# A change to a kernel

A Trainium2 kernel in raw Bass. Each change is traced through the code before it is run; then its result is given, and at the end why.

## The inputs

From the reference program:

~~~python
D_MODEL = 1024
BATCH = 1
SEQ = 256
DEPTH = 2
N_A_LAYERS = DEPTH // 2
N_B_LAYERS = DEPTH - N_A_LAYERS
EPS = 1e-6
D_FF = 2816
FFN_RES = 0.5
HGRN_HEADS = 8
HGRN_EXPAND = 128
HGRN_F_DIM = HGRN_HEADS * HGRN_EXPAND
HGRN_V_HEAD = D_MODEL // HGRN_HEADS
HGRN_CHUNK = 64
HGRN_IN_DIM = 2 * HGRN_F_DIM + 2 * D_MODEL
DIFF_HEADS = 8
DIFF_HEAD_DIM = D_MODEL // (2 * DIFF_HEADS)
DIFF_V_DIM = 2 * DIFF_HEAD_DIM
DIFF_Q_DIM = 2 * DIFF_HEADS * DIFF_HEAD_DIM
DIFF_KV_DIM = 2 * DIFF_HEADS * DIFF_HEAD_DIM + DIFF_HEADS * DIFF_V_DIM
Q_BLOCK = 128
N_BUCKETS = 32
MAX_DISTANCE = 128
kernel_name = "yoco_hgrn2_diffattn_macaron"
_drawn_inputs = setup_inputs
def setup_inputs(seed: int = 0) -> dict:
    key = jax.random.key(seed)
    ks = jax.random.split(key, 16)
    f32 = jnp.float32
    def nrm(k, shape, fan_in):
        return jax.random.normal(k, shape, f32) * fan_in ** -0.5
    def gain(k, shape):
        return 1.0 + 0.02 * jax.random.normal(k, shape, f32)
    return {
        "x": jax.random.normal(ks[0], (BATCH, SEQ, D_MODEL), f32),
        "norm_w": gain(ks[1], (DEPTH, 3, D_MODEL)),
        "ffn_w_in": nrm(ks[2], (DEPTH, 2, D_MODEL, 2 * D_FF), D_MODEL),
        "ffn_w_out": nrm(ks[3], (DEPTH, 2, D_FF, D_MODEL), D_FF),
        "hgrn_w_in": nrm(ks[4], (N_A_LAYERS, D_MODEL, HGRN_IN_DIM), D_MODEL),
        "hgrn_lower_bounds": 0.1 * jax.random.normal(ks[5], (DEPTH, HGRN_F_DIM), f32),
        "hgrn_gnorm_w": gain(ks[6], (N_A_LAYERS, HGRN_V_HEAD)),
        "hgrn_w_out": nrm(ks[7], (N_A_LAYERS, D_MODEL, D_MODEL), D_MODEL),
        "kv_norm_w": gain(ks[8], (D_MODEL,)),
        "w_kv": nrm(ks[9], (D_MODEL, DIFF_KV_DIM), D_MODEL),
        "rel_bias": 0.5 * jax.random.normal(ks[10], (N_BUCKETS, DIFF_HEADS), f32),
        "diff_w_q": nrm(ks[11], (N_B_LAYERS, D_MODEL, DIFF_Q_DIM), D_MODEL),
        "diff_lambda": 0.1 * jax.random.normal(ks[12], (N_B_LAYERS, 4, DIFF_HEAD_DIM), f32),
        "diff_subln_w": gain(ks[13], (N_B_LAYERS, DIFF_V_DIM)),
        "diff_w_out": nrm(ks[14], (N_B_LAYERS, D_MODEL, D_MODEL), D_MODEL),
        "final_norm_w": gain(ks[15], (D_MODEL,)),
    }
def setup_inputs(seed=0):
    import zlib
    import numpy as np
    out = dict(_drawn_inputs(seed))
    spreads = {}
    factors = {'hgrn_lower_bounds': 6.85,
     'hgrn_gnorm_w': 4.164,
     'kv_norm_w': 4.4,
     'diff_subln_w': 5.939,
     'final_norm_w': 2.862}
    for name, (base, spread) in spreads.items():
        noise = np.random.default_rng([zlib.crc32(name.encode()), seed]).standard_normal(out[name].shape)
        drawn = base * np.exp(spread * noise) if base else spread * noise
        out[name] = __import__('jax').numpy.asarray(drawn.astype(out[name].dtype))
    for name, factor in factors.items():
        out[name] = (out[name] * factor).astype(out[name].dtype)
    return out
~~~

## The kernel

This version passes the check below. Parts that the changes do not touch are left out, as marked.

~~~python
import math
import concourse.bass as bass
import numpy as np
from concourse import mybir
from concourse.alu_op_type import AluOpType as ALU
F32 = mybir.dt.float32
F32R = mybir.dt.float32r
U32 = mybir.dt.uint32
ACT = mybir.ActivationFunctionType
AX_X = mybir.AxisListType.X
ds = bass.ds
P = 128
EPS = 1e-6
MASKED = -3.0e38
CHUNK = 64
N_BUCKETS = 32
MAX_DISTANCE = 128
RING = 4
LOTS = 8
def shape_constants(T):
    ident = np.eye(P, dtype=np.float32)
# ... lines 22 to 30 left out
    onehot = (np.arange(N_BUCKETS)[:, None] == bucket[None, :]).astype(np.float32)
    return {"c_ident": ident, "c_causal": causal, "c_resets": np.ascontiguousarray(resets),
            "c_onehot": onehot}
def trunk(nc, x, norm_w, ffn_w_in, ffn_w_out, hgrn_w_in, hgrn_lower_bounds, hgrn_gnorm_w,
          hgrn_w_out, kv_norm_w, w_kv, rel_bias, diff_w_q, diff_lambda, diff_subln_w,
          diff_w_out, final_norm_w, c_ident, c_causal, c_resets, c_onehot, out):
    _, T, D = x.shape
    F = ffn_w_out.shape[2]
    H = rel_bias.shape[1]
    KD, KF, TB = D // P, F // P, T // P
    NP_IN = F // 256
    NP_OUT = D // 256
    HP = H // 2
    DH = diff_lambda.shape[2]
    LAMBDA_INIT = 0.8 - 0.6 * math.exp(-0.3 * 1)
    assert T == 256 and D == 1024 and KF == 22 and H == 8 and DH == 64
    WHOLE = [(0, 4), (4, 4)]
# ... lines 48 to 57 left out
    S_DOUT = S_DIFF + 4
    S_FFN4 = S_DOUT + NP_OUT
    S_END = S_FFN4 + FFN_SLABS
    FFNS = [(S_FFN1, 0), (S_FFN2, 1), (S_FFN3, 2), (S_FFN4, 3)]
    W_NORM = {0: 0, 1: KD, 2: 2 * KD, 3: 3 * KD, 4: 4 * KD, 5: 5 * KD, 6: 7 * KD}
    W_KV = 6 * KD
    W_LB = 8 * KD
# ... lines 65 to 70 stand in the diff
        where = at[0] if offset is None else offset
        if offset is None:
            at[0] += -(-size // 32) * 32
        return nc.alloc_sbuf_tensor_at(name, list(shape), dt, offset=where), where
    raw, _ = place("raw", [P, LOTS, 4, 256], F32)
    w_hi, _ = place("w_hi", [P, RING, 8, 256], F32R)
    w_lo, _ = place("w_lo", [P, RING, 8, 256], F32R)
    x_hi, _ = place("x_hi", [P, KD, T], F32R)
    x_lo, _ = place("x_lo", [P, KD, T], F32R)
    h_hi, at_hhi = place("h_hi", [P, KF, T], F32R)
    h_lo, at_hlo = place("h_lo", [P, KF, T], F32R)
    resid, _ = place("resid", [P, KD, T], F32)
    k_T, at_w = place("k_T", [P, 2 * HP, T], F32)
    v_all, _ = place("v_all", [P, TB, D], F32)
    kx_hi, at_z = place("kx_hi", [P, KD, T], F32R)
    kx_lo, _ = place("kx_lo", [P, KD, T], F32R)
    rstd_b, _ = place("rstd_b", [P, T], F32)
    ident, _ = place("ident", [P, P], F32)
    ones, _ = place("ones", [P, P], F32)
# ... lines 90 to 94 left out
    cols, _ = place("cols", [P, NCOL], F32)
    small, _ = place("small", [P, 64], F32)
    assert at[0] <= 229344, at[0]
    m_sq, r_col = small[:, 0:2], small[:, 2:4]
    neg_half = small[:, 4:8]
    lb, om_lb = small[:, 8:16], small[:, 16:24]
    lam4, neg_lam = small[:, 24:28], small[:, 28:29]
    o_ss, o_ms, o_rs = small[:, 32:36], small[:, 36:40], small[:, 40:44]
    neg_mx, p_sum, p_rcp, p_rl = (small[:, a:a + 4] for a in (44, 48, 52, 56))
    sub_w = small[:, 60:61]
    AX_, AY_ = at_hhi + 4 * KD * T, at_hlo + 4 * KD * T
    B2 = 4 * 512
    def scratch(name, shape, offset):
        return place(name, shape, F32, offset)[0]
    x_rows = scratch("x_rows", [P, TB, D], at_z)
    vec_rows = scratch("vec_rows", [P, P], at_z + 8192)
    lam_rows = scratch("lam_rows", [P, 4, DH], at_z + 8704)
    onehot = scratch("onehot", [N_BUCKETS, T], at_z + 9728)
    table = scratch("table", [N_BUCKETS, H], at_z + 10752)
    bias_rows = scratch("bias_rows", [H, T + P], at_z + 10784)
# ... lines 115 to 117 left out
    hv = scratch("hv", [P, TB, 256], at_w + 512 + B2)
    hgate = scratch("hgate", [P, TB, 256], at_w + 512 + 2 * B2)
    kd_rows = scratch("kd_rows", [P, TB, 2, P], at_w + 512 + 3 * B2)
    a_T = scratch("a_T", [P, 2, TB, P], at_w + 512 + 4 * B2)
# ... lines 122 to 127 left out
    o_sb = scratch("o_sb", [P, TB, 2, P], AY_ + 4 * B2)
    o_sq = scratch("o_sq", [P, TB, 2, P], AY_ + 5 * B2)
    bias = scratch("bias", [P, H, T], at_z)
# ... lines 131 to 136 left out
    y_rows = scratch("y_rows", [P, TB, D], at_z)
    y_w = scratch("y_w", [P, KD, T], at_w)
    banks = [nc.alloc_psum_tensor(f"bank{b}", [P, 512], F32) for b in range(8)]
    bias_dram = nc.dram_tensor("bias_scratch", [H, T + P], F32, kind="Internal")
    bias_wide = nc.dram_tensor("bias_wide", [P, H * (T + P)], F32, kind="Internal")
    def sem(name):
        return nc.alloc_semaphore(name)
# ... lines 144 to 150 stand in the diff
    brow_done, brow_ready, bias_stored, bias_widened, bias_landed = (
# ... lines 152 to 157 stand in the diff
    sumsq_step, stat_done, ms_ready, rstd_ready, diag_ready, rb_done, rb_ready = (
        sem("sumsq_step"), sem("stat_done"), sem("ms_ready"), sem("rstd_ready"), sem("diag_ready"),
        sem("rb_done"), sem("rb_ready"))
    gate_scaled, silu_ready, hid_ready, hidh_ready, hidl_ready = (
        sem("gate_scaled"), sem("silu_ready"), sem("hid_ready"), sem("hidh_ready"), sem("hidl_ready"))
    fr_ready, fsig_ready, f_ready, lg_ready, bc_ready, d_ready, k_ready = (
        sem("fr_ready"), sem("fsig_ready"), sem("f_ready"), sem("lg_ready"), sem("bc_ready"), sem("d_ready"), sem("k_ready"))
    qr_ready, qsig_ready, q_ready = sem("qr_ready"), sem("qsig_ready"), sem("q_ready")
    e_ready, ki_ready, kqd_ready = sem("e_ready"), sem("ki_ready"), sem("kqd_ready")
    coreA_done, kdr_ready, aT_ready, coreB_done, st_ready = (
        sem("coreA_done"), sem("kdr_ready"), sem("aT_ready"), sem("coreB_done"), sem("st_ready"))
    hv_ready, gsig_ready, hgate_ready = sem("hv_ready"), sem("gsig_ready"), sem("hgate_ready")
    o_done, o_ready, osq_ready, oss_ready, oms_ready, ors_ready, on_step = (
        sem("o_done"), sem("o_ready"), sem("osq_ready"), sem("oss_ready"), sem("oms_ready"), sem("ors_ready"), sem("on_step"))
    oT_done, oh_ready, ol_ready = sem("oT_done"), sem("oh_ready"), sem("ol_ready")
    kv_ready, qT_ready = sem("kv_ready"), sem("qT_ready")
    sc_done, sc_ready, nmx_ready, exp_ready, rcp_ready, rl_ready, pa_ready, pr_ready, pT_done, pT_ready = (
        sem("sc_done"), sem("sc_ready"), sem("nmx_ready"), sem("exp_ready"), sem("rcp_ready"), sem("rl_ready"),
        sem("pa_ready"), sem("pr_ready"), sem("pT_done"), sem("pT_ready"))
    yw_ready, y_turned, y_ready, y_stored = sem("yw_ready"), sem("y_turned"), sem("y_ready"), sem("y_stored")
# ... lines 178 to 185 left out
    def _(sp):
        def lot(s, i, b, src):
            m = 2 * s + b
            kc = src.shape[1]
            if m >= LOTS:
                sp.wait_ge(lo_split, m - LOTS + 1 + 8 * i)
            sp.dma_start(raw[:, m % LOTS, 0:kc, :], src).then_inc(lot_landed[m % LOTS], 16)
        def slab(s, i, w, k_first, lots, col):
            for b, (k0, kc) in enumerate(lots):
                lot(s, i, b, w[:, k_first + k0:k_first + k0 + kc, ds(col, 256)])
        def ffn(base, l, j):
# ... lines 197 to 205 left out
                start = 2
            loops = (NP_IN - start) // 2
            with sp.Fori(0, loops) as i:
                pair(base + 2 * start, i, i * 512 + start * 256)
                pair(base + 2 * start + 2, i, i * 512 + (start + 1) * 256)
            if start + 2 * loops < NP_IN:
                pair(base + 2 * NP_IN - 2, 0, (NP_IN - 1) * 256)
            with sp.Fori(0, NP_OUT) as i:
                for q, (k_first, lots) in enumerate(QUARTERS):
                    slab(base + 2 * NP_IN + q, i, wout, k_first, lots, i * 256)
        for half in range(2):
# ... lines 217 to 222 stand in the diff
            for q, col in enumerate((D, 0, 2 * D, 3 * D)):
                slab(S_HGRN + 4 * hp + q, 0, wh, 0, WHOLE, col + hp * 256)
        who = hgrn_w_out[0].rearrange("(k p) n -> p k n", p=P)
        for dp in range(NP_OUT):
            slab(S_HOUT + dp, 0, who, 0, WHOLE, dp * 256)
        ffn(S_FFN2, 0, 1)
        wkv = w_kv.rearrange("(k p) n -> p k n", p=P)
        with sp.Fori(0, 2) as i:
            for q in range(4):
                slab(S_KV + q, i, wkv, 0, WHOLE, i * D + q * 256)
# ... lines 233 to 240 left out
        for j in range(4):
            tb, half = divmod(j, 2)
            sp.wait_ge(y_ready, j + 1)
            sp.dma_start(out[0, tb * P:(tb + 1) * P, half * 512:(half + 1) * 512],
                         y_rows[:, tb, half * 512:(half + 1) * 512]).then_inc(y_stored, 16)
        sp.wait_ge(y_stored, 64)
    @block.tensor
    def _(pe):
        mm = nc.tensor.matmul
        def three(o, whi, wlo, xhi, xlo, first, last):
            mm(o, whi, xhi, start=first, stop=False)
            mm(o, whi, xlo, start=False, stop=False)
            return mm(o, wlo, xhi, start=False, stop=last)
        def split_wait(s, i, b):
            pe.wait_ge(lo_split, 2 * s + b + 1 + 8 * i)
        def features(s, i, lots, outs, ahi, alo, k_first=0, first=True, last=True, act=None, middle=None):
            for g in range(2):
                for b, (k0, kc) in enumerate(lots):
                    if g == 0:
                        split_wait(s, i, b)
                    for k in range(k0, k0 + kc):
# ... lines 262 to 265 left out
                        ins = three(outs[g], w_hi[:, s % RING, k, wc], w_lo[:, s % RING, k, wc],
# ... lines 267 to 270 left out
            ins.then_inc(slab_used, 1)
        def tokens(s, i, bank, ahi, alo):
            for tb in range(TB):
                for b, (k0, kc) in enumerate(WHOLE):
                    if tb == 0:
                        split_wait(s, i, b)
                    for k in range(k0, k0 + kc):
                        t = slice(tb * P, (tb + 1) * P)
                        o = bank[:, tb * 256:(tb + 1) * 256]
                        mm(o, ahi[:, k, t], w_hi[:, s % RING, k, :], start=k == 0, stop=False)
                        mm(o, alo[:, k, t], w_hi[:, s % RING, k, :], start=False, stop=False)
                        ins = mm(o, ahi[:, k, t], w_lo[:, s % RING, k, :], start=False, stop=k == KD - 1)
            ins.then_inc(slab_used, 1)
# ... lines 284 to 290 stand in the diff
            ins.then_inc(stat_done, 1)
        def spread(r):
            pe.wait_ge(diag_ready, r + 1)
            mm(banks[5][:, 0:T], ones[:], diag[:], start=True, stop=True).then_inc(rb_done, 1)
        def x_chunk(r):
            return (xl_ready, lambda k: 8 * r + k + 1)
        def ffn(base, f, r_in, r_out, stats):
            def pair(s, i, p, act=None, mid=()):
                g_bank, u_bank = fh(p)
# ... lines 300 to 306 stand in the diff
                features(s + 1, i, WHOLE, two(banks[u_bank]), x_hi, x_lo)
# ... lines 308 to 313 stand in the diff
                pair(base + 6, i, 3)
            pair(base + 20, 0, 10)
            sb = base + 2 * NP_IN
            def out_pair(s, i, c, wait):
                if wait:
                    pe.wait_ge(resid_ready, 8 * r_out + c + 1 - 4 + 1 + 2 * i)
# ... lines 320 to 328 left out
        def mixer_out(base, m, r_out):
            for dp in range(NP_OUT):
                if dp >= 2:
                    pe.wait_ge(resid_ready, 8 * r_out + 2 * dp - 2)
                b = [banks[4 + (2 * dp + g) % 4][:, 0:T] for g in range(2)]
                features(base + dp, 0, WHOLE, b, h_hi, h_lo, middle=even_done,
                         act=(ol_ready, lambda k: HP * m + k // 2 + 1))
        def turn_out(m, p):
            pe.wait_ge(on_step, (2 * (p + 1) if m == 0 else 2 * HP + p + 1))
            for head in range(2):
                for tb in range(TB):
                    ins = nc.tensor.transpose(banks[5][:, head * T + tb * P:head * T + (tb + 1) * P],
# ... lines 341 to 349 stand in the diff
                ins = nc.tensor.transpose(banks[4 + c // 2][:, (c % 2) * T + tb * P:(c % 2) * T + (tb + 1) * P],
                                          x_rows[:, tb, c * P:(c + 1) * P], ident[:])
# ... lines 352 to 361 stand in the diff
            pe.wait_ge(ki_ready, i + 1)
            pe.wait_ge(hgate_ready, i + 1)
            for tb in range(TB):
                for head in range(2):
                    nc.tensor.transpose(banks[4][:, (2 * tb + head) * P:(2 * tb + head + 1) * P],
                                        kd[:, head, tb * P:(tb + 1) * P], ident[:])
            for head in range(2):
                for tb in range(TB):
                    t = slice(tb * P, (tb + 1) * P)
                    ins = mm(banks[5][:, (2 * head + tb) * P:(2 * head + tb + 1) * P], ki[:, head, t],
                             qi[:, head, t], start=True, stop=True)
            ins.then_inc(coreA_done, 1)
        def core_b(i):
            pe.wait_ge(kdr_ready, i + 1)
            pe.wait_ge(hv_ready, i + 1)
            for head in range(2):
                for c in range(3):
                    tok = slice(CHUNK * (c % 2), CHUNK * (c % 2) + CHUNK)
                    ins = mm(u_of(head, c), kd_rows[tok, c // 2, head, :],
                             hv[tok, c // 2, head * P:(head + 1) * P], start=True, stop=True)
            ins.then_inc(coreB_done, 1)
        def core_c(i):
            pe.wait_ge(aT_ready, i + 1)
            pe.wait_ge(st_ready, 6 * (i + 1))
            for tb in range(TB):
                for head in range(2):
                    lo = (2 * tb + head) * P
                    ins = mm(banks[4][:, lo:lo + P], a_T[:, head, tb, :], hv[:, tb, head * P:(head + 1) * P],
                             start=True, stop=tb == 0)
                    for c in (2 * tb, 2 * tb + 1):
                        if c:
                            rows = slice(CHUNK * (c % 2), CHUNK * (c % 2) + CHUNK)
                            ins = mm(banks[4][rows, lo:lo + P], qe[:, head, c * CHUNK:(c + 1) * CHUNK],
                                     state[:, head, c - 1, :], start=False, stop=True, skip_group_check=tb == 0)
            ins.then_inc(o_done, 1)
        def head_pair(s, i, prev, first):
            if not first:
                pe.wait_ge(fr_ready, i + prev + 1)
            features(s, i, WHOLE, two(banks[0]), x_hi, x_lo, act=x_chunk(1) if first else None)
# ... lines 401 to 440 left out
        def scores(h):
# ... lines 442 to 444 left out
            rows = slice(DH * (h % 2), DH * (h % 2) + DH)
# ... lines 446 to 456 left out
        def values(h):
# ... lines 458 to 463 left out
            mm(o0, p_T[:, h % 2, 0:P], v_all[:, 0, vc], start=True, stop=True)
            mm(o1, p_T[:, h % 2, P:2 * P], v_all[:, 0, vc], start=True, stop=False)
            ins = mm(o1, p_T[:, h % 2, 2 * P:NS], v_all[:, 1, vc], start=False, stop=True)
            if h % 2:
                ins.then_inc(o_done, 1)
        for j in range(4):
            features(S_DIFF + j, 0, WHOLE, two(banks[j]), x_hi, x_lo,
# ... lines 471 to 479 left out
        for h in range(H):
            turn_probs(h)
            if h + 2 < H:
# ... lines 483 to 489 left out
        for c in range(KD):
            pe.wait_ge(yw_ready, c + 1)
            for tb in range(TB):
                bank = banks[2 * tb + c // 4]
                ins = nc.tensor.transpose(bank[:, (c % 4) * P:(c % 4 + 1) * P], y_w[:, c, tb * P:(tb + 1) * P], ident[:])
        ins.then_inc(y_turned, 1)
        stat(6)
    @block.scalar
    def _(act):
# ... lines 499 to 509 stand in the diff
            if r == 3:
                A(kx_hi[:, ds(cc, 1), :], resid[:, ds(cc, 1), :], ACT.Copy,
                  scale=cols[:, ds(cc + W_KV, 1)]).then_inc(kxh_ready, 1)
            A(x_hi[:, ds(cc, 1), :], resid[:, ds(cc, 1), :], ACT.Copy,
              scale=cols[:, ds(cc + W_NORM[r], 1)]).then_inc(xh_ready, 1)
        def ffn(base, f, r_out):
            def pair(s, i, p, lots_g=WHOLE, lots_u=WHOLE):
                split(s + 4, i, lots_g)
                act.wait_ge(gate_scaled, NP_IN * f + p + 1 + 2 * i)
                A(gate_s[:, p % 2, :], gate_s[:, p % 2, :], ACT.Silu).then_inc(silu_ready, 1)
                split(s + 5, i, lots_u)
                act.wait_ge(hid_ready, NP_IN * f + p + 1 + 2 * i)
                A(h_hi[:, ds(2 * p + 4 * i, 2), :], gate_s[:, p % 2, :].rearrange("p (c t) -> p c t", c=2),
                  ACT.Copy).then_inc(hidh_ready, 1)
# ... lines 524 to 530 left out
            def out_pair(s, i, dp, lots4):
                for q in range(3):
                    if lots4[q]:
                        split(s + 4 + q, i, lots4[q])
                for g in range(2):
                    if r_out < 6:
                        x_high(r_out, 2 * dp + g, i, 2)
                if lots4[3]:
                    split(s + 7, i, lots4[3])
# ... lines 540 to 543 left out
        def mixer_out(base, r_out):
            for dp in range(NP_OUT):
                for g in range(2):
                    x_high(r_out, 2 * dp + g)
                split(base + dp + 4, 0, WHOLE)
        def o_square(n):
            act.wait_ge(o_ready, n)
            A(o_sq[:], o_sb[:], ACT.Square).then_inc(osq_ready, 1)
        def o_high(n, p, w):
# ... lines 553 to 575 stand in the diff
        act.wait_ge(lam_dot, 1)
        A(lam4[:, 2:4], lam4[:, 0:2], ACT.Exp).then_inc(lam_exp, 1)
        act.wait_ge(brow_ready, 1)
        act.wait_ge(brow_set, 1)
        act.dma_start(bias_dram[:, :], bias_rows[:]).then_inc(bias_stored, 16)
        ffn(S_FFN1, 0, 1)
        act.wait_ge(bias_stored, 16)
        act.dma_start(bias_wide[:, :], bias_dram.ap().rearrange("h r -> (h r)").partition_broadcast(P)
                      ).then_inc(bias_widened, 16)
        def head_pair(s, i, prev, first):
            n = i + (0 if first else prev + 1)
            split(s + 4, i, WHOLE)
            act.wait_ge(fr_ready, n + 1)
            A(fg[:], fr[:], ACT.Sigmoid).then_inc(fsig_ready, 1)
            split(s + 5, i, WHOLE)
            act.wait_ge(qr_ready, n + 1)
            A(sg[:], qr[:], ACT.Sigmoid).then_inc(qsig_ready, 1)
            act.wait_ge(f_ready, n + 1)
            A(lg[:], fg[:], ACT.Ln).then_inc(lg_ready, 1)
            act.wait_ge(d_ready, n + 1)
            A(e2[:], dm[:], ACT.Exp, scale=-1.0).then_inc(e_ready, 1)
            A(e3[:], dl[:], ACT.Exp).then_inc(e_ready, 1)
            A(e1[:], dm[:], ACT.Exp).then_inc(e_ready, 1)
            A(e0[:], bc[:], ACT.Exp).then_inc(e_ready, 1)
            split(s + 6, i, WHOLE)
            if not first:
                o_square(i + prev + 1)
            split(s + 7, i, WHOLE)
            act.wait_ge(slab_used, s + 4 + 4 * i)
            if not first:
                act.wait_ge(on_step, 2 * (i + prev + 1))
            for tb in range(TB):
                ins = A(hgate[:, tb, :], banks[3][:, tb * 256:(tb + 1) * 256], ACT.Sigmoid, scale=r_col[:, tb:tb + 1])
            ins.then_inc(gsig_ready, 1)
            if not first:
                o_high(i + prev + 1, i + prev, cols[:, W_GN:W_GN + 1])
# ... lines 612 to 615 left out
        o_high(HP, HP - 1, cols[:, W_GN:W_GN + 1])
        mixer_out(S_HOUT, 2)
        ffn(S_FFN2, 1, 3)
        for j in range(8):
            split(S_KV + j + 4, 0, WHOLE)
        ffn(S_FFN3, 2, 4)
        act.wait_ge(bias_widened, 16)
        act.dma_start(bias[:], bass.AP(bias_wide, P - 1, [[H * (T + P) - 1, P], [T + P, H], [1, T]])
                      ).then_inc(bias_landed, 16)
        def exps(h):
# ... lines 626 to 628 left out
            for m in range(2):
                for blk, (a, b) in enumerate(((0, P), (P, NS))):
                    j = 2 * m + blk
                    ins = A(sc[:, h % 2, m, a:b], sc[:, h % 2, m, a:b], ACT.Exp, bias=neg_mx[:, j:j + 1],
                            accum_out=p_sum[:, j:j + 1])
            ins.then_inc(exp_ready, 1)
        for j in range(3):
            split(S_DIFF + j + 4, 0, WHOLE)
        exps(0)
        split(S_DIFF + 7, 0, WHOLE)
        for h in range(H):
            if h + 1 < H:
                exps(h + 1)
            act.wait_ge(pT_done, h + 1)
            A(p_T[:, h % 2, :], banks[4][:, 0:NS], ACT.Copy).then_inc(pT_ready, 1)
            if h % 2:
# ... lines 645 to 648 left out
                A(o_sb[:].rearrange("p b h e -> p (b h e)"), banks[6 + (h // 2) % 2][:], ACT.Copy).then_inc(o_ready, 1)
# ... lines 650 to 652 left out
        ffn(S_FFN4, 3, 6)
        act.wait_ge(y_turned, 1)
        act.wait_ge(rstd_ready, 7)
        for half in range(2):
            A(y_rows[:, 0, half * 512:(half + 1) * 512], banks[half][:], ACT.Copy, scale=r_col[:, 0:1]).then_inc(y_ready, 1)
    @block.vector
    def _(dve):
# ... lines 660 to 669 stand in the diff
                dve.wait_ge(kxh_ready, c + 1 + f * i)
                V.scalar_tensor_tensor(kx_lo[:, ds(cc, 1), :], resid[:, ds(cc, 1), :], cols[:, ds(cc + W_KV, 1)],
                                       kx_hi[:, ds(cc, 1), :].bitcast(F32), ALU.mult, ALU.subtract).then_inc(kxl_ready, 1)
            dve.wait_ge(xh_ready, 8 * r + c + 1 + f * i)
            V.scalar_tensor_tensor(x_lo[:, ds(cc, 1), :], resid[:, ds(cc, 1), :], cols[:, ds(cc + W_NORM[r], 1)],
                                   x_hi[:, ds(cc, 1), :].bitcast(F32), ALU.mult, ALU.subtract).then_inc(xl_ready, 1)
        def bcast(ap):
            return ap[:].unsqueeze(1).to_broadcast([P, 2, T])
        def pair_ap(ap):
# ... lines 679 to 685 stand in the diff
                ins = V.tensor_scalar(diag[:, tb * P:(tb + 1) * P], ident[:], r_col[:, tb:tb + 1], None, ALU.mult)
            ins.then_inc(diag_ready, 1)
        def rb_copy(r):
            dve.wait_ge(rb_done, r + 1)
            V.tensor_copy(rstd_b[:], banks[5][:, 0:T]).then_inc(rb_ready, 1)
# ... lines 691 to 699 stand in the diff
                g_bank, u_bank = fh(p)
                V.tensor_tensor(pair_ap(gate_s[:, p % 2, :]), pair_ap(banks[g_bank][:]), bcast(rstd_b),
                                ALU.mult).then_inc(gate_scaled, 1)
                if not (first and stats):
                    split(s + 4, i, lots_g)
                dve.wait_ge(slab_used, s + 2 + 4 * i)
                dve.wait_ge(silu_ready, NP_IN * f + p + 1 + 2 * i)
                V.tensor_tensor(gate_s[:, p % 2, :], gate_s[:, p % 2, :], banks[u_bank][:],
                                ALU.mult).then_inc(hid_ready, 1)
                split(s + 5, i, lots_u)
                dve.wait_ge(hidh_ready, NP_IN * f + p + 1 + 2 * i)
                hh = h_hi[:, ds(2 * p + 4 * i, 2), :]
                V.tensor_tensor(h_lo[:, ds(2 * p + 4 * i, 2), :], pair_ap(gate_s[:, p % 2, :]), hh.bitcast(F32),
                                ALU.subtract).then_inc(hidl_ready, 1)
# ... lines 714 to 720 left out
            def chunk(s, c, g, done):
                done()
                V.scalar_tensor_tensor(half_out[:, g, :], banks[4 + c % 4][:, 0:T], 0.5, rstd_b[:], ALU.mult,
                                       ALU.mult).then_inc(half_ready, 1)
                dve.wait_ge(half_ready, 8 * f + c + 1)
                V.tensor_tensor(resid[:, c, :], resid[:, c, :], half_out[:, g, :], ALU.add).then_inc(resid_ready, 1)
                if r_out < 6:
                    x_low(r_out, c)
                else:
                    dve.wait_ge(resid_ready, 8 * r_out + c + 1)
                    V.tensor_scalar(y_w[:, c, :], resid[:, c, :], cols[:, W_NORM[6] + c:W_NORM[6] + c + 1], None,
                                    ALU.mult).then_inc(yw_ready, 1)
            for dp in range(NP_OUT):
                s = sb + 4 * dp
                nxt = [(q, s + 4 + q, QUARTERS[q][1] if dp < NP_OUT - 1 else WHOLE) for q in range(4)]
                for q, ns, lots in nxt[:3]:
                    if ns < S_END:
                        split(ns, 0, lots)
                chunk(s, 2 * dp, 0, lambda: dve.wait_ge(even_done, NP_OUT * (r_out - 1) + dp + 1))
                chunk(s, 2 * dp + 1, 1, lambda: dve.wait_ge(slab_used, s + 4))
                if nxt[3][1] < S_END:
                    split(nxt[3][1], 0, nxt[3][2])
        def mixer_out(base, r_out):
            for dp in range(NP_OUT):
                for g in range(2):
# ... lines 746 to 748 left out
                    else:
                        dve.wait_ge(slab_used, base + dp + 1)
                    V.tensor_tensor(resid[:, c, :], resid[:, c, :], banks[4 + c % 4][:, 0:T], ALU.add).then_inc(resid_ready, 1)
                    x_low(r_out, c)
                split(base + dp + 4, 0, WHOLE)
        def o_norm(n, gated):
            dve.wait_ge(osq_ready, n)
            V.tensor_reduce(o_ss.rearrange("p (b h) -> p b h", b=TB), o_sq[:], AX_X, ALU.add).then_inc(oss_ready, 1)
            dve.wait_ge(oss_ready, n)
            V.tensor_scalar(o_ms, o_ss, 1.0 / P, EPS, ALU.mult, ALU.add).then_inc(oms_ready, 1)
        def o_scale(n, gated, n_step):
# ... lines 760 to 762 left out
            V.tensor_tensor(flat, flat, rs, ALU.mult).then_inc(on_step, 1)
            if gated:
                dve.wait_ge(on_step, n_step - 1)
                V.tensor_tensor(o_sb[:].rearrange("p b h e -> p b (h e)"), o_sb[:].rearrange("p b h e -> p b (h e)"),
                                hgate[:], ALU.mult).then_inc(on_step, 1)
        def o_low(n, p, w):
# ... lines 769 to 783 stand in the diff
        V.tensor_tensor(lb_tmp[:, 0:2, :], lbr, lb.unsqueeze(1).to_broadcast([P, 2, KD]), ALU.subtract).then_inc(lb_step, 1)
        dve.wait_ge(lam_landed, 16)
        for j in range(2):
# ... lines 787 to 794 stand in the diff
        V.reciprocal(lb, om_lb).then_inc(lb_step, 1)
        dve.wait_ge(lb_step, 4)
        V.tensor_tensor(lb, lb, lb_tmp[:, 2, :], ALU.mult).then_inc(lb_step, 1)
        dve.wait_ge(lb_step, 5)
        V.tensor_scalar(om_lb, lb, -1.0, 1.0, ALU.mult, ALU.add).then_inc(lb_step, 1)
        dve.wait_ge(lam_exp, 1)
        V.tensor_tensor(neg_lam, lam4[:, 3:4], lam4[:, 2:3], ALU.subtract).then_inc(lam_step, 1)
        dve.wait_ge(lam_step, 1)
        V.tensor_scalar(neg_lam, neg_lam, -LAMBDA_INIT, None, ALU.add).then_inc(lam_step, 1)
        V.tensor_scalar(sub_w, cols[:, W_SUB:W_SUB + 1], 1.0 - LAMBDA_INIT, None, ALU.mult).then_inc(lam_step, 1)
        ffn(S_FFN1, 0, 0, 1, True, 1)
        dve.wait_ge(hg_landed, 32)
# ... lines 807 to 817 left out
        def b_evac(n):
# ... lines 819 to 821 left out
            for c in (1, 2):
                for head in range(2):
                    dve.wait_ge(st_ready, 6 * n + 2 * c + head - 1)
                    V.scalar_tensor_tensor(state[:, head, c, :], state[:, head, c - 1, :],
                                           e0[:, head, c * CHUNK + CHUNK - 1:c * CHUNK + CHUNK],
                                           u_of(head, c), ALU.mult, ALU.add).then_inc(st_ready, 1)
# ... lines 828 to 830 left out
        def head_pair(s, i, prev, first):
            n = i + (0 if first else prev + 1)
            pv = None if first else i + prev
            if first:
                ms(1)
                split(s + 4, i, WHOLE)
# ... lines 837 to 839 left out
            dve.wait_ge(slab_used, s + 1 + 4 * i)
            V.tensor_tensor(fr[:], pair_ap(banks[0][:]), bcast(rstd_b), ALU.mult).then_inc(fr_ready, 1)
# ... lines 842 to 844 left out
            dve.wait_ge(slab_used, s + 2 + 4 * i)
            V.tensor_tensor(qr[:], pair_ap(banks[1][:]), bcast(rstd_b), ALU.mult).then_inc(qr_ready, 1)
# ... lines 847 to 856 left out
            V.tensor_scalar(kk[:], fg[:], -1.0, 1.0, ALU.mult, ALU.add).then_inc(k_ready, 1)
            dve.wait_ge(lg_ready, n + 1)
            V.tensor_tensor_scan(bc[:].rearrange("p h t -> p (h t)"), resets[:], lg[:].rearrange("p h t -> p (h t)"),
                                 0.0, ALU.mult, ALU.add).then_inc(bc_ready, 1)
# ... lines 861 to 863 left out
            V.tensor_tensor(by_chunk(dl), b3[:, :, CHUNK - 1:CHUNK].to_broadcast([P, 8, CHUNK]), b3, ALU.subtract).then_inc(d_ready, 1)
# ... lines 865 to 867 left out
            dve.wait_ge(slab_used, s + 3 + 4 * i)
# ... lines 869 to 873 left out
            V.tensor_tensor(ki[:], kk[:], e2[:], ALU.mult).then_inc(ki_ready, 1)
# ... lines 875 to 904 left out
        for j in range(8):
            dve.wait_ge(slab_used, S_KV + j + 1)
            if j < 4:
                V.tensor_tensor(k_T[:, 2 * j:2 * j + 2, :], pair_ap(banks[j % 4][:]), bcast(rstd_b), ALU.mult).then_inc(kv_ready, 1)
# ... lines 909 to 916 left out
        def add_bias(h):
            dve.wait_ge(sc_done, h + 1)
            for m in range(2):
                for blk, (a, b) in enumerate(((0, P), (P, NS))):
                    j = 2 * m + blk
                    V.tensor_tensor_reduce(out=sc[:, h % 2, m, a:b], in0=banks[2 * (h % 2) + m][:, a:b],
                                           in1=bias[:, h, P - a:T], scale=1.0, scalar=MASKED, op0=ALU.add, op1=ALU.max,
                                           accum_out=neg_mx[:, j:j + 1]).then_inc(sc_ready, 1)
            dve.wait_ge(sc_ready, 4 * (h + 1))
            V.tensor_scalar(neg_mx, neg_mx, -1.0, None, ALU.mult).then_inc(nmx_ready, 1)
        def q_evac(j):
            n = (0, HP, 2, HP + 2)[j]
            dve.wait_ge(slab_used, S_DIFF + j + 1)
            V.scalar_tensor_tensor(q_T[:, n:n + 2, :], pair_ap(banks[j][:]), DH ** -0.5, bcast(rstd_b),
                                   ALU.mult, ALU.mult).then_inc(qT_ready, 1)
# ... lines 932 to 946 left out
        for h in range(H):
            dve.wait_ge(exp_ready, h + 1)
            V.reciprocal(p_rcp, p_sum).then_inc(rcp_ready, 1)
            if h + 1 < H:
                add_bias(h + 1)
            dve.wait_ge(rcp_ready, h + 1)
            V.tensor_scalar(p_rl[:, 0:2], p_rcp[:, 2:4], neg_lam, None, ALU.mult).then_inc(rl_ready, 1)
            for blk, (a, b) in enumerate(((0, P), (P, NS))):
                V.tensor_scalar(pa[:, a:b], sc[:, h % 2, 0, a:b], p_rcp[:, blk:blk + 1], None, ALU.mult).then_inc(pa_ready, 1)
            dve.wait_ge(rl_ready, h + 1)
            dve.wait_ge(pa_ready, 2 * (h + 1))
            for blk, (a, b) in enumerate(((0, P), (P, NS))):
                V.scalar_tensor_tensor(pr[:, h % 2, a:b], sc[:, h % 2, 1, a:b], p_rl[:, blk:blk + 1], pa[:, a:b],
                                       ALU.mult, ALU.add).then_inc(pr_ready, 1)
# ... lines 961 to 970 left out
        ms(6)
        dve.wait_ge(y_turned, 1)
        dve.wait_ge(rstd_ready, 7)
        dve.wait_ge(y_ready, 2)
        for half in range(2):
            V.tensor_scalar(y_rows[:, 1, half * 512:(half + 1) * 512], banks[2 + half][:], r_col[:, 1:2], None,
                            ALU.mult).then_inc(y_ready, 1)
    @block.gpsimd
    def _(pool):
        G = nc.gpsimd
        G.memset(ones[:], 1.0).then_inc(ones_set, 1)
        G.memset(neg_half, -0.5).then_inc(neg_set, 1)
        G.memset(bias_rows[:, T:T + P], MASKED).then_inc(brow_set, 1)
        G.memset(a_T[:], 0.0).then_inc(aT_zeroed, 1)
        pool.wait_ge(neg_set, 1)
        def stats(r):
            pool.wait_ge(resid_ready, 8 * r + 1)
# ... lines 988 to 996 stand in the diff
        def o_rstd(n):
            pool.wait_ge(oms_ready, n)
            G.tensor_tensor(o_rs, o_ms, neg_half, ALU.pow).then_inc(ors_ready, 1)
        def head_pair(n, prev):
            pool.wait_ge(qsig_ready, n + 1)
            G.tensor_tensor(qq[:], qr[:], sg[:], ALU.mult).then_inc(q_ready, 1)
# ... lines 1003 to 1005 left out
                pool.wait_ge(o_done, prev + 1)
            G.tensor_tensor(kd[:], kk[:], e3[:], ALU.mult)
            pool.wait_ge(e_ready, 4 * n + 3)
            pool.wait_ge(q_ready, n + 1)
            G.tensor_tensor(qi[:], qq[:], e1[:], ALU.mult)
            pool.wait_ge(e_ready, 4 * n + 4)
# ... lines 1012 to 1018 stand in the diff
            head_pair(n, n - 1)
        o_rstd(HP)
        for r in (2, 3, 4):
            stats(r)
        for p in range(HP):
            o_rstd(HP + p + 1)
        stats(5)
        stats(6)
    block.__exit__(None, None, None)
_INS = ["x", "norm_w", "ffn_w_in", "ffn_w_out", "hgrn_w_in", "hgrn_lower_bounds", "hgrn_gnorm_w", "hgrn_w_out",
        "kv_norm_w", "w_kv", "rel_bias", "diff_w_q", "diff_lambda", "diff_subln_w", "diff_w_out", "final_norm_w"]
def kernel(**inputs):
# ... lines 1031 to 1035 left out
    given.update(shape_constants(given["x"].shape[1]))
    for name, a in given.items():
        arrays[f"in_{name}"] = a
        args.append(nc.dram_tensor(f"in_{name}", a.shape, mybir.dt.from_np(a.dtype), kind="ExternalInput").ap())
    shape = given["x"].shape
    args.append(nc.dram_tensor("out_y", shape, F32, kind="ExternalOutput").ap())
# ... lines 1042 to 1044 left out
~~~

## The check

Each version is built for the chip and then run in the instruction-level simulator with its race detector on. The run must end, and the outputs must be finite and agree with the reference within bounds. A version can fail by a data race, a semaphore race, a deadlock, NaN or inf, wrong values, a read of memory that it has not written, or a refusal by the build. The simulator fills memory that was never written with NaN and refuses most reads of bytes that still belong to an earlier tile.

## Change 1, to the kernel above

~~~diff
--- before.py
+++ after.py
@@ -65,6 +65,11 @@
     W_GN = 10 * KD
     W_SUB = W_GN + 1
     NCOL = W_SUB + 1
+    VECTORS = [(norm_w.rearrange("l s (c p) -> (l s c) p", p=P), 0),
+               (kv_norm_w.rearrange("(c p) -> c p", p=P), W_KV),
+               (final_norm_w.rearrange("(c p) -> c p", p=P), W_NORM[6]),
+               (hgrn_lower_bounds.rearrange("l (c p) -> (l c) p", p=P), W_LB),
+               (hgrn_gnorm_w, W_GN), (diff_subln_w, W_SUB)]
     at = [16512]
     def place(name, shape, dt, offset=None):
         size = 4 * int(np.prod(shape[1:]))
@@ -144,7 +149,8 @@
     lot_landed = [sem(f"lot_landed{j}") for j in range(LOTS)]
     hi_split, lo_split, slab_used = sem("hi_split"), sem("lo_split"), sem("slab_used")
     x_landed = [sem(f"x_landed{j}") for j in range(2)]
-    vec_landed, ident_landed, hg_landed = sem("vec_landed"), sem("ident_landed"), sem("hg_landed")
+    vec_landed = [sem("vec_landed_sp"), sem("vec_landed_act")]
+    ident_landed, hg_landed = sem("ident_landed"), sem("hg_landed")
     tab_landed, lam_landed = sem("tab_landed"), sem("lam_landed")
     ones_set, neg_set, aT_zeroed, brow_set = sem("ones_set"), sem("neg_set"), sem("aT_zeroed"), sem("brow_set")
     x_turned, vec_turned, cols_ready = sem("x_turned"), sem("vec_turned"), sem("cols_ready")
@@ -152,6 +158,7 @@
         sem("brow_done"), sem("brow_ready"), sem("bias_stored"), sem("bias_widened"), sem("bias_landed"))
     lb_step, lb_exp, lam_dot, lam_exp, lam_step = (
         sem("lb_step"), sem("lb_exp"), sem("lam_dot"), sem("lam_exp"), sem("lam_step"))
+    resid_act = sem("resid_act")
     even_done, half_ready, resid_ready = sem("even_done"), sem("half_ready"), sem("resid_ready")
     xh_ready, xl_ready, kxh_ready, kxl_ready = (
         sem("xh_ready"), sem("xl_ready"), sem("kxh_ready"), sem("kxl_ready"))
@@ -217,6 +224,8 @@
             sp.dma_start(x_rows[:, :, half * 512:(half + 1) * 512],
                          x[0].rearrange("(b p) d -> p b d", p=P)[:, :, half * 512:(half + 1) * 512]
                          ).then_inc(x_landed[half], 16)
+        for v, row in VECTORS[::2]:
+            sp.dma_start(vec_rows[row:row + v.shape[0], :], v).then_inc(vec_landed[0], 16)
         ffn(S_FFN1, 0, 0)
         wh = hgrn_w_in[0].rearrange("(k p) n -> p k n", p=P)
         for hp in range(HP):
@@ -284,7 +293,7 @@
         def two(bank):
             return [bank[:, 0:T], bank[:, T:2 * T]]
         def stat(r):
-            pe.wait_ge(sumsq_step, 15 * (r + 1))
+            pe.wait_ge(sumsq_step, 15 * r)
             for tb in range(TB):
                 ins = mm(banks[4][:, tb:tb + 1], sumsq[:, tb * P:(tb + 1) * P], ones[:, 0:1],
                          start=True, stop=True)
@@ -300,7 +309,7 @@
                 if p >= 2 or not isinstance(i, int):
                     pe.wait_ge(gate_scaled, NP_IN * f + p - 1 + 2 * i)
                 features(s, i, WHOLE, two(banks[g_bank]), x_hi, x_lo, act=act)
-                if mid:
+                if mid and r_in:
                     stat(r_in)
                 if p >= 2 or not isinstance(i, int):
                     pe.wait_ge(hid_ready, NP_IN * f + p - 1 + 2 * i)
@@ -308,6 +317,8 @@
                 if mid:
                     spread(r_in)
             pair(base, 0, 0, act=x_chunk(r_in), mid=stats)
+            if r_in == 0:
+                pe.wait_ge(brow_ready, 1)
             pair(base + 2, 0, 1)
             with pe.Fori(0, 4) as i:
                 pair(base + 4, i, 2)
@@ -341,9 +352,11 @@
                                               o_sb[:, tb, head, :], ident[:])
             ins.then_inc(oT_done, 1)
         pe.wait_ge(ident_landed, 16)
-        pe.wait_ge(vec_landed, 16 * 6)
-        nc.tensor.transpose(banks[0][:, 0:NCOL], vec_rows[0:NCOL, :], ident[0:NCOL, 0:NCOL]).then_inc(vec_turned, 1)
         for c in range(KD):
+            if c == 2:
+                for q in range(2):
+                    pe.wait_ge(vec_landed[q], 16 * 3)
+                nc.tensor.transpose(banks[0][:, 0:NCOL], vec_rows[0:NCOL, :], ident[0:NCOL, 0:NCOL]).then_inc(vec_turned, 1)
             if c % 4 == 0:
                 pe.wait_ge(x_landed[c // 4], 16)
             for tb in range(TB):
@@ -352,10 +365,9 @@
             if c % 2:
                 ins.then_inc(x_turned, 1)
         pe.wait_ge(tab_landed, 32)
-        mm(banks[1][0:H, 0:T], table[:], onehot[:], start=True, stop=True).then_inc(brow_done, 1)
+        mm(banks[3][0:H, 0:T], table[:], onehot[:], start=True, stop=True).then_inc(brow_done, 1)
         pe.wait_ge(ones_set, 1)
         pe.wait_ge(cols_ready, 1)
-        pe.wait_ge(brow_ready, 1)
         ffn(S_FFN1, 0, 0, 1, True)
         def core_a(i):
             pe.wait_ge(kqd_ready, i + 1)
@@ -499,11 +511,13 @@
         A = nc.scalar.activation
         def split(s, i, lots):
             for b, (k0, kc) in enumerate(lots):
-                m = 2 * s + b
-                act.wait_ge(lot_landed[m % LOTS], 16 * (m // LOTS + 1) + 16 * i)
-                if b == 0 and s >= RING:
-                    act.wait_ge(slab_used, s - RING + 1 + 4 * i)
-                A(w_hi[:, s % RING, k0:k0 + kc, :], raw[:, m % LOTS, 0:kc, :], ACT.Copy).then_inc(hi_split, 1)
+                split_lot(2 * s + b, i, k0, kc)
+        def split_lot(m, i, k0, kc):
+            s = m // 2
+            act.wait_ge(lot_landed[m % LOTS], 16 * (m // LOTS + 1) + 16 * i)
+            if m % 2 == 0 and s >= RING:
+                act.wait_ge(slab_used, s - RING + 1 + 4 * i)
+            A(w_hi[:, s % RING, k0:k0 + kc, :], raw[:, m % LOTS, 0:kc, :], ACT.Copy).then_inc(hi_split, 1)
         def x_high(r, c, i=0, f=1):
             act.wait_ge(resid_ready, 8 * r + c + 1 + f * i)
             cc = c + f * i
@@ -553,23 +567,43 @@
             act.wait_ge(oT_done, n)
             A(h_hi[:, ds(2 * p, 2), :], banks[5][:].rearrange("p (c t) -> p c t", c=2), ACT.Copy,
               scale=w).then_inc(oh_ready, 1)
+        def x_first(c):
+            A(x_hi[:, c, :], resid[:, c, :], ACT.Copy,
+              scale=cols[:, c + W_NORM[0]:c + W_NORM[0] + 1]).then_inc(xh_ready, 1)
+        def resid_chunks(j):
+            act.wait_ge(x_turned, j + 1)
+            for c in (2 * j, 2 * j + 1):
+                A(resid[:, c, :], banks[4 + j][:, (c % 2) * T:(c % 2 + 1) * T], ACT.Copy).then_inc(resid_act, 1)
+            for c in (2 * j, 2 * j + 1):
+                act.wait_ge(resid_act, c // 4 * 2 + c % 2 + 1)
+                x_first(c)
         act.dma_start(ident[:], c_ident).then_inc(ident_landed, 16)
-        rows = 0
-        for v in (norm_w.rearrange("l s (c p) -> (l s c) p", p=P), kv_norm_w.rearrange("(c p) -> c p", p=P),
-                  final_norm_w.rearrange("(c p) -> c p", p=P),
-                  hgrn_lower_bounds.rearrange("l (c p) -> (l c) p", p=P), hgrn_gnorm_w, diff_subln_w):
-            n = v.shape[0]
-            act.dma_start(vec_rows[rows:rows + n, :], v).then_inc(vec_landed, 16)
-            rows += n
+        for v, row in VECTORS[1::2]:
+            act.dma_start(vec_rows[row:row + v.shape[0], :], v).then_inc(vec_landed[1], 16)
+        act.wait_ge(ones_set, 1)
+        A(small[:, 61:62], ones[:, 0:1], ACT.Copy)
         act.dma_start(table[:], rel_bias).then_inc(tab_landed, 16)
         act.dma_start(onehot[:], c_onehot).then_inc(tab_landed, 16)
         act.dma_start(lam_rows[:], diff_lambda[0].partition_broadcast(P)).then_inc(lam_landed, 16)
         act.dma_start(causal[:], c_causal).then_inc(hg_landed, 16)
         act.dma_start(resets[:], c_resets).then_inc(hg_landed, 16)
         act.wait_ge(cols_ready, 1)
-        for c in range(KD):
-            x_high(0, c)
-        for s in range(4):
+        act.wait_ge(resid_ready, 2)
+        x_first(0)
+        act.wait_ge(resid_ready, 4)
+        x_first(1)
+        resid_chunks(1)
+        split_lot(0, 0, 0, 4)
+        act.wait_ge(resid_ready, 8)
+        x_first(4)
+        x_first(5)
+        resid_chunks(3)
+        split_lot(1, 0, 4, 4)
+        split(1, 0, WHOLE)
+        for tb in range(TB):
+            ins = A(x_rows[:, tb, :], x_rows[:, tb, :], ACT.Square, accum_out=m_sq[:, tb:tb + 1])
+        ins.then_inc(stat_done, 1)
+        for s in range(2, 4):
             split(s, 0, WHOLE)
         act.wait_ge(lb_step, 2)
         A(lb_tmp[:, 2:4, :], lb_tmp[:, 0:2, :], ACT.Exp).then_inc(lb_exp, 1)
@@ -660,10 +694,12 @@
         V = nc.vector
         def split(s, i, lots):
             for b, (k0, kc) in enumerate(lots):
-                m = 2 * s + b
-                dve.wait_ge(hi_split, m + 1 + 8 * i)
-                V.tensor_tensor(w_lo[:, s % RING, k0:k0 + kc, :], raw[:, m % LOTS, 0:kc, :],
-                                w_hi[:, s % RING, k0:k0 + kc, :].bitcast(F32), ALU.subtract).then_inc(lo_split, 1)
+                split_lot(2 * s + b, i, k0, kc)
+        def split_lot(m, i, k0, kc):
+            s = m // 2
+            dve.wait_ge(hi_split, m + 1 + 8 * i)
+            V.tensor_tensor(w_lo[:, s % RING, k0:k0 + kc, :], raw[:, m % LOTS, 0:kc, :],
+                            w_hi[:, s % RING, k0:k0 + kc, :].bitcast(F32), ALU.subtract).then_inc(lo_split, 1)
         def x_low(r, c, i=0, f=1):
             cc = c + f * i
             if r == 3:
@@ -679,7 +715,7 @@
             return ap.rearrange("p (c t) -> p c t", c=2)
         def ms(r):
             dve.wait_ge(stat_done, r + 1)
-            V.tensor_scalar(m_sq, banks[4][:, 0:2], 1.0 / D, EPS, ALU.mult, ALU.add).then_inc(ms_ready, 1)
+            V.tensor_scalar(m_sq, banks[4][:, 0:2] if r else m_sq, 1.0 / D, EPS, ALU.mult, ALU.add).then_inc(ms_ready, 1)
         def diagonal(r):
             dve.wait_ge(rstd_ready, r + 1)
             for tb in range(TB):
@@ -691,9 +727,11 @@
         def ffn(base, f, r_in, r_out, stats, n_rb):
             def pair(s, i, p, lots_g=WHOLE, lots_u=WHOLE, first=False):
                 if first and stats:
-                    ms(r_in)
+                    if r_in:
+                        ms(r_in)
                     split(s + 4, i, lots_g)
-                    diagonal(r_in)
+                    if r_in:
+                        diagonal(r_in)
                     rb_copy(r_in)
                     dve.wait_ge(rb_ready, n_rb)
                 dve.wait_ge(slab_used, s + 1 + 4 * i)
@@ -769,15 +807,30 @@
             dve.wait_ge(oh_ready, n)
             V.scalar_tensor_tensor(h_lo[:, ds(2 * p, 2), :], pair_ap(banks[5][:]), w,
                                    h_hi[:, ds(2 * p, 2), :].bitcast(F32), ALU.mult, ALU.subtract).then_inc(ol_ready, 1)
+        def resid_chunks(j):
+            dve.wait_ge(x_turned, j + 1)
+            for c in (2 * j, 2 * j + 1):
+                V.tensor_copy(resid[:, c, :], banks[4 + j][:, (c % 2) * T:(c % 2 + 1) * T]).then_inc(resid_ready, 2)
+        resid_chunks(0)
         dve.wait_ge(vec_turned, 1)
         V.tensor_copy(cols[:], banks[0][:, 0:NCOL]).then_inc(cols_ready, 1)
         dve.wait_ge(cols_ready, 1)
-        for c in range(KD):
-            dve.wait_ge(x_turned, c // 2 + 1)
-            V.tensor_copy(resid[:, c, :], banks[4 + c // 2][:, (c % 2) * T:(c % 2 + 1) * T]).then_inc(resid_ready, 1)
+        x_low(0, 0)
+        x_low(0, 1)
+        resid_chunks(2)
+        x_low(0, 2)
+        x_low(0, 3)
+        split_lot(0, 0, 0, 4)
+        for c in range(4, KD):
             x_low(0, c)
-        for s in range(4):
+        split_lot(1, 0, 4, 4)
+        ms(0)
+        for s in range(1, 4):
             split(s, 0, WHOLE)
+            if s == 1:
+                diagonal(0)
+                dve.wait_ge(brow_done, 1)
+                V.tensor_copy(bias_rows[:, 0:T], banks[3][0:H, 0:T]).then_inc(brow_ready, 1)
         lbr = cols[:, W_LB:W_LB + 2 * KD].rearrange("p (l c) -> p l c", l=2)
         V.tensor_tensor(lb, lbr[:, 0, :], lbr[:, 1, :], ALU.max).then_inc(lb_step, 1)
         dve.wait_ge(lb_step, 1)
@@ -787,8 +840,6 @@
             ins = V.tensor_tensor_reduce(out=lam_rows[:, 2 * j, :], in0=lam_rows[:, 2 * j, :], in1=lam_rows[:, 2 * j + 1, :],
                                          scale=1.0, scalar=0.0, op0=ALU.mult, op1=ALU.add, accum_out=lam4[:, j:j + 1])
         ins.then_inc(lam_dot, 1)
-        dve.wait_ge(brow_done, 1)
-        V.tensor_copy(bias_rows[:, 0:T], banks[1][0:H, 0:T]).then_inc(brow_ready, 1)
         dve.wait_ge(lb_exp, 1)
         V.tensor_tensor(om_lb, lb_tmp[:, 2, :], lb_tmp[:, 3, :], ALU.add).then_inc(lb_step, 1)
         dve.wait_ge(lb_step, 3)
@@ -988,9 +1039,9 @@
             G.tensor_tensor(sumsq[:], resid[:, 0, :], resid[:, 0, :], ALU.mult).then_inc(sumsq_step, 1)
             with pool.Fori(1, KD) as c:
                 pool.wait_ge(resid_ready, c + 8 * r + 1)
-                pool.wait_ge(sumsq_step, c * 2 + 15 * r - 1)
+                pool.wait_ge(sumsq_step, c * 2 + 15 * r - 16)
                 G.tensor_tensor(square[:], resid[:, ds(c, 1), :], resid[:, ds(c, 1), :], ALU.mult).then_inc(sumsq_step, 1)
-                pool.wait_ge(sumsq_step, c * 2 + 15 * r)
+                pool.wait_ge(sumsq_step, c * 2 + 15 * r - 15)
                 G.tensor_tensor(sumsq[:], sumsq[:], square[:], ALU.add).then_inc(sumsq_step, 1)
             pool.wait_ge(ms_ready, r + 1)
             G.tensor_tensor(r_col, m_sq, neg_half[:, 0:2], ALU.pow).then_inc(rstd_ready, 1)
@@ -1012,7 +1063,8 @@
             G.tensor_tensor(qe[:], qq[:], e0[:], ALU.mult).then_inc(kqd_ready, 1)
             if prev is not None:
                 o_rstd(prev + 1)
-        stats(0)
+        pool.wait_ge(ms_ready, 1)
+        G.tensor_tensor(r_col, m_sq, neg_half[:, 0:2], ALU.pow).then_inc(rstd_ready, 1)
         stats(1)
         head_pair(0, None)
         with pool.Fori(1, HP) as n:
~~~

### Trace

1. Hunks in order.
- `VECTORS`: six sources with rows 0, 48, 56, 64, 80, 81 of `vec_rows`.
- `vec_landed` becomes two semaphores, and `resid_act` is new.
- SP loads `VECTORS[::2]`.
- PE: `stat` waits `15 * r`; `stat(0)` is dropped; a `brow_ready` wait precedes pair 1 of FFN1; the vector transpose (bank 0) moves into `c == 2`; the bias matmul moves from bank 1 to bank 3.
- ACT: `split_lot`, `x_first`, `resid_chunks` (banks 5 and 7), the loads of `VECTORS[1::2]`, a copy into `small[:, 61:62]`, and a Square in place on `x_rows` with `accum_out=m_sq`.
- DVE: `split_lot`; `ms(0)` reads `m_sq`; `resid_chunks` (banks 4 and 6) increments by 2; the bias-row copy moves earlier.
- Pool: the `sumsq_step` counts drop by 15, and `stats(0)` becomes one pow.

2. Vector rows. With KD = 8 the old running rows were 0 (48 rows), 48, 56, 64 (16 rows), 80, 81. These equal 0, `W_KV`, `W_NORM[6]`, `W_LB`, `W_GN`, `W_SUB`. Each queue issues three DMAs, so each semaphore ends at 48, and PE waits `16 * 3` on both. That is the full count, so all rows have landed.

3. Producers of `resid` in round 0. PE increments `x_turned` after c = 1, 3, 5, 7, for banks 4, 5, 6, 7.
- DVE `resid_chunks(0)` waits `x_turned >= 1` and copies c0 and c1: `resid_ready` goes to 2, then 4.
- DVE `resid_chunks(2)` waits 3 and copies c4 and c5: 6, then 8. The total of 8 matches the `8 * r` bases of later rounds.
- ACT waits 2 for c0, 4 for c1, and 8 for c4 and c5.
- ACT `resid_chunks(1)`: `c // 4 * 2 + c % 2 + 1` gives 1 for c2 and 2 for c3. `resid_chunks(3)` gives 3 for c6 and 4 for c7. These match the four increments of `resid_act`.
Each bank has one evacuating engine, and PE writes each bank fully before its increment. No two engines meet on banks 4 to 7 here.

4. Order of `xh_ready`. ACT runs `x_first` for c = 0, 1, 2, 3, 4, 5, 6, 7, all incremented from ACT, so the value c+1 names chunk c. `x_low(0, c)` waits `xh_ready >= c + 1`. That increment follows ACT's wait on the chunk's producer, so DVE's read of `resid[:, c]` is ordered transitively. `cols` is covered by `cols_ready` on both engines. The head of `x_low` is printed without a `resid_ready` wait of its own.

5. Could the new interleave deadlock? DVE copies c0 and c1, waits `vec_turned` (PE at c = 2, which needs only DMAs), then copies `cols`. ACT passes `cols_ready` and does c0 to c3. DVE's `resid_chunks(2)` needs only `x_low(0,1)` and `x_turned >= 3`, so ACT's wait for 8 is met. `hi_split` and `lo_split` still count lots 0, 1, 2, 3, and so on in order. DVE's `ms(0)` needs `stat_done >= 1`, from ACT after `split(1)`, which needs only `lot_landed`. Pool's pow follows, then `diagonal(0)`, then `brow_ready`, then DVE splits 2 and 3. PE's pair 0 needs `lo_split` up to 4 and `diag_ready >= 1`. DVE raises `lo_split` to 4 before `diagonal(0)`. No cycle forms, wherever `spread` stands.

6. Square against the readers of `x_rows`. Is PE done transposing when ACT overwrites it? `resid_chunks(3)` contains `act.wait_ge(x_turned, j + 1)` with j = 3, the increment on the last transpose. The Trainium skill's "TensorE: Matmul & The Clock Gate" states that matmuls complete in program order. That same wait also carries both `x_landed` values. `x_rows` spans bytes 0 to 8191 from `at_z`, and `vec_rows` starts at 8192, so they are disjoint.

7. Value of the statistic. `x_rows` is laid out `(b p) d -> p b d`, so the free-dimension sum of squares gives one token per partition and column tb. This is the layout that the old matmul put in `banks[4][:, tb]`. `1.0 / D` and `EPS` then apply unchanged. The two Squares write different columns, and the increment is attached to the second. `ms(0)` rewrites `m_sq` in place after `stat_done >= 1`. The column is first written by the accumulator output, whose result is the sum along the free dimension. The counts hold: ACT gives `stat_done` = 1, and PE's `stat(1)` gives 2, which `ms(1)` awaits.

8. Later reuse of the squared region: of the printed buffers, `kx_hi`, `bias` and `y_rows` are written far later, behind `ms(0)` and the FFN chains.

9. Pool counts. In `stats(1)` the first product makes `sumsq_step` 1. At c = 1 the waits are 2+15−16 = 1 and 2+15−15 = 2. At c = 7 they are 13 and 14, ending at 15, and PE's `stat(1)` waits 15. For r = 6 the first product gives 76, c = 1 waits 76 and 77, and the end value 90 equals `15 * 6`. `stats(1)` waits `resid_ready >= 9`, which is the first FFN1 chunk. The pow follows `neg_set` and `ms_ready >= 1`.

10. Bank 5: `spread(0)` writes it, and ACT now reads it in `resid_chunks(1)`. The chain runs from those copies through the later Square, `stat_done`, `ms_ready`, `rstd_ready` and `diag_ready` to PE. ACT also waited `resid_act >= 2` on those copies. The write is ordered after the reads.

11. Bank 3. PE writes the bias rows and increments `brow_done`. DVE waits for it and reads bank 3, and PE waits `brow_ready >= 1` before pair 1. The definition of `fh` is left out, so the banks of pair 0 cannot be read. The moved wait protects bank 3 from pair 1 onward, which suffices when pair 0 uses banks 0 and 1. Bank 0 is freed by `pe.wait_ge(cols_ready, 1)`. `bias_rows` is still read by ACT after `brow_ready` and `brow_set`.

12. Banks 4, 6 and 7 are next written by PE in the FFN1 output phase or later. PE has by then waited on `xl_ready` up to 8, which follows every evacuation. With `stat(0)` gone, nothing writes bank 4 early.

13. The dummy copy reads `ones` after `ones_set` and writes `small[:, 61:62]`. No named slice covers that column, since `sub_w` is 60:61. It has no reader.

14. Did removed waits drop an ordering? The old `x_high(0, c)` waits are replaced as in step 3. DVE's two copies write different chunks, and its own later read in `x_low` goes through `xh_ready`. The waits on `resid_ready` at 2, 4 and 8 fall on exact reached values from one engine. `diagonal(0)` reads `ident` behind `x_turned`. `r_col` is written once before `rstd_ready`. In FFN1 pair 0, `rb_copy(0)` keeps its `rb_done` wait.

15. Weighing. No printed line yields a race, a deadlock or a wrong value. The riskiest new accesses are the in-place Square on `x_rows`, closed by `act.wait_ge(x_turned, j + 1)` at j = 3, and DVE's read of bank 3, closed by `pe.wait_ge(brow_ready, 1)` provided the unprinted `fh(0)` avoids bank 3. The version is expected to pass.

Verdict before the run: it passes the check (chance of passing: 80 in 100).

### Result

The version passed the check.

## Why change 1 passed

A near version failed with a data race:

~~~text
RaceCondition: Single-core race (core 0)
READ(raw_49) without proper synchronization with prior op WRITE(raw_49) that updates lot_landed0 to 32, but this READ only waited on lot_landed0 >= 16. The prior op is SDMA packets on HWDGE queue of SP (qSPDynamicHW) engines 0,1,2,3,4,5,6,7,8,9,10,11,12,13,14,15 (#13 on engine 0).
[cut]
~~~

From that version to this one (the hunks that bear on the fault; 5 others are left out):

~~~diff
--- before.py
+++ after.py
@@ -823,5 +824,5 @@
         for c in range(4, KD):
             x_low(0, c)
-        split_lot(0, 0, 4, 4)
+        split_lot(1, 0, 4, 4)
         ms(0)
         for s in range(1, 4):
~~~

The weight staging buffer `raw` is a ring of `LOTS` = 8 slots. SP refills a slot only after `sp.wait_ge(lo_split, m - LOTS + 1 + 8 * i)`, so the n-th increment of `lo_split` must come from the read of lot n−1. The change unrolls the first DVE splits by hand, and `split_lot(1, 0, 4, 4)` keeps that order: it waits `hi_split >= 2`, reads slot 1, and raises `lo_split` to 2.

The near version had `split_lot(0, 0, 4, 4)` there. That call reads slot 0 a second time, after `split_lot(0, 0, 0, 4)` has already raised `lo_split` to 1. SP's lot 8 needs only 8 − 8 + 1 = 1, so its DMA into slot 0, which takes `lot_landed0` from 16 to 32, is unordered against that second read. The read carried only `lot_landed0 >= 16`, through `hi_split >= 1`, which matches the message. The message does not name the reading engine; the printed waits leave the DVE subtraction, since ACT's first read of slot 0 completes before `hi_split` reaches 1 and its next read of that slot waits `lot_landed0 >= 32`. The rule comes from the code. In the passing kernel `split` computed `m = 2 * s + b`, so each of ACT and DVE read each lot once. By the code, the near version would also form `w_lo` for chunks 4 to 7 from the wrong lot (the message does not show this).

On a chip. No chip run of this version is shown, and a pass in the simulator leaves that open.

The trace in hindsight. Step 5 came closest to the deciding point with "`hi_split` and `lo_split` still count lots 0, 1, 2, 3", but it used that order only against deadlock. It never set it against SP's slot-reuse wait on `lo_split`, the ordering that the near version broke, and step 15 ranked other accesses as riskiest. Step 11 rested on the left-out `fh`; the pass settles, for the simulator, that pair 0 does not race on bank 3. Step 7 assumed that `accum_out` starts fresh in unwritten `m_sq`; finite, correct outputs settle that in the simulator only.

To carry over. When a looped producer-consumer step on a ring buffer is unrolled into hand-written calls, recompute each call's slot index and check that the n-th increment of the freeing semaphore follows the last read of the slot that the refilling DMA's wait assumes free.
